# A change to a kernel

A Trainium2 kernel in raw Bass. Each change is traced through the code before it is run; then its result is given, and at the end why.

## The inputs

From the reference program:

~~~python
D_MODEL = 1024
BATCH = 1
SEQ = 256
DEPTH = 2
HEAD_DIM = 64
N_HEADS = 16
D_MIX = N_HEADS * HEAD_DIM
N_HEADS_A = 8
N_KV_A = 2
WINDOW = 128
N_HEADS_B = 4
MOBA_BLOCK = 256
MOBA_TOPK = 3
N_HEADS_C = 4
C_KV_LATENT = 128
N_IDX_HEADS = 4
IDX_DIM = 64
DSA_TOPK = 256
D_FF = 2816
N_BUCKETS = 32
MAX_DISTANCE = 128
RMS_EPS = 1e-6
Q_BLOCK = 128
A_Q = N_HEADS_A * HEAD_DIM
A_KV = N_KV_A * HEAD_DIM
B_QKV = N_HEADS_B * HEAD_DIM
C_Q = N_HEADS_C * HEAD_DIM
C_QIDX = N_IDX_HEADS * IDX_DIM
COL_SIZES = (A_Q, A_KV, A_KV, B_QKV, B_QKV, B_QKV, C_Q, C_KV_LATENT, C_QIDX, IDX_DIM, N_IDX_HEADS)
D_IN = A_Q + 2 * A_KV + 3 * B_QKV + C_Q + C_KV_LATENT + C_QIDX + IDX_DIM + N_IDX_HEADS
N_MIXERS = 2
N_CONV_LAYERS = (DEPTH + 1) // 2
N_ATTN_LAYERS = DEPTH // 2
CONV_WIDTH = 31
HEAD_DIM_2 = D_MODEL // N_HEADS
D_ATTN = N_HEADS * HEAD_DIM_2
BLOCK_Q = 128
LN_EPS = 1e-5
_first_inputs = second_inputs
_narrow_inputs = second_inputs
ATTN_WIDTH = N_HEADS * HEAD_DIM
def setup_inputs(seed=0):
    out = dict(first_inputs(seed))
    for name, value in second_inputs(seed + 1).items():
        if name != "x":
            out[name + "_2"] = value
    for name, value in third_inputs(seed + 2).items():
        if name != "x":
            out[name + "_3"] = value
    return out
def setup_inputs(seed=0):
    import zlib
    import numpy as np
    out = dict(_drawn_inputs(seed))
    spreads = {}
    factors = {'l0_attn_norm_3': 8.0,
     'l0_w_in_3': 3.757,
     'l0_cmp_pe_k_3': 8.0,
     'l0_cmp_w1_k_3': 8.0,
     'l0_cmp_w2_k_3': 8.0,
     'l0_cmp_pe_v_3': 64.0,
     'l0_cmp_w1_v_3': 8.0,
     'l0_cmp_w2_v_3': 7.749,
     'l0_w_out_3': 3.55,
     'l0_ffn_norm_3': 8.0,
     'l0_peer_wq_3': 8.0,
     'l0_peer_keys_3': 8.0,
     'l0_peer_u_3': 8.0,
     'l0_peer_v_3': 8.0,
     'l1_attn_norm_3': 8.0,
     'l1_w_in_3': 3.092,
     'l1_f_bias_3': 64.0,
     'l1_w_out_3': 3.064,
     'l1_ffn_norm_3': 22.883,
     'l1_peer_wq_3': 8.0,
     'l1_peer_keys_3': 8.0,
     'l1_peer_u_3': 8.0,
     'l1_peer_v_3': 8.0,
     'final_norm_3': 7.846}
    for name, (base, spread) in spreads.items():
        noise = np.random.default_rng([zlib.crc32(name.encode()), seed]).standard_normal(out[name].shape)
        drawn = base * np.exp(spread * noise) if base else spread * noise
        out[name] = __import__('jax').numpy.asarray(drawn.astype(out[name].dtype))
    for name, factor in factors.items():
        out[name] = (out[name] * factor).astype(out[name].dtype)
    return out
~~~

## The kernel

This version passes the check below. Parts that the changes do not touch are left out, as marked.

~~~python
import itertools
import math
from contextlib import ExitStack
import numpy as np
import concourse.bass as bass
from concourse import mybir
F32 = mybir.dt.float32
F32R = mybir.dt.float32r
U32 = mybir.dt.uint32
BF16 = mybir.dt.bfloat16
ALU = mybir.AluOpType
ACT = mybir.ActivationFunctionType
AX_X = mybir.AxisListType.X
P = 128
T = 256
TT = T // P
D = 1024
DC = D // P
# ... lines 19 to 21 left out
FF = 2816
FC = FF // P
# ... lines 24 to 34 left out
PH = 8
# ... lines 36 to 38 left out
HALF = ROUNDS // 2
# ... lines 40 to 61 left out
    half = np.float32(HD // 2)
# ... lines 63 to 89 left out
CONST_W = _at
VECTORS = [(f"ffn1_norm{l}", 8) for l in range(2)] + [(f"mix_norm{l}", 8) for l in range(2)] \
    + [(f"ffn2_norm{l}", 8) for l in range(2)] + [("final_norm", 8)] + [(f"kv_norm{l}", 1) for l in range(2)] \
    + [(f"g2_{l}_{n}", 8) for l in range(2) for n in range(3)] + [("final_g2", 8)] \
# ... lines 94 to 105 left out
HIDDEN_W = FC * 2 * T
class Signal:
    def __init__(self, ctx, nc, name, step=1):
        self.sem = ctx.enter_context(nc.semaphore(name))
        self.step, self.count, self.start = step, 0, 0
    def up(self):
        self.count += self.step
# ... lines 113 to 118 stand in the diff
    def __init__(self, nc, dram, out, ctx, plan):
        self.nc, self.dram, self.out, self.plan = nc, dram, out, plan
        self.signals = []
        at = -(-nc.sbuf_base // 64) * 64
        end = nc.sbuf_usable_end // 64 * 64
        def sbuf(name, width, dt=F32, alias=None):
            nonlocal at
            place = at if alias is None else alias
            if alias is None:
# ... lines 128 to 130 left out
        def signal(name, step=1):
            self.signals.append(Signal(ctx, nc, name, step))
            return self.signals[-1]
        psum = ctx.enter_context(nc.psum_tensor("psum", [P, 8 * BANK], F32))
        self.banks = [psum[:, i * BANK:(i + 1) * BANK] for i in range(8)]
        self.bank_pairs = [psum[:, 2 * i * BANK:2 * (i + 1) * BANK].rearrange("p (e k) -> p e k", e=2) for i in range(4)]
        places = [at + 4 * SLAB * i for i in range(RING)]
        self.slabs = [sbuf(f"slab{i}", SLAB) for i in range(RING)]
        self.low = [sbuf(f"slab_low{i}", SLAB, F32R, place) for i, place in enumerate(places)]
        self.high = [sbuf(f"slab_high{i}", SLAB, F32R) for i in range(PARTS)]
        self.x = sbuf("x", DC * T).rearrange("p (c t) -> p c t", t=T)
        self.h = sbuf("h_parts", DC * 2 * T, F32R).rearrange("p (c a t) -> p c a t", a=2, t=T)
        self.consts = sbuf("consts", CONST_W)
# ... lines 144 to 151 left out
        self.rounded, self.slab_done = signal("slab_rounded"), signal("slab_done")
        self.rest = signal("slab_rest")
        self.x_done = signal("x_done")
        self.squared, self.squares_added = signal("squared"), signal("squares_added")
        self.summed, self.meaned, self.rooted = signal("squares_summed"), signal("mean_ready"), signal("root_ready")
        self.scaled, self.h_rounded, self.h_ready = signal("scaled"), signal("h_rounded"), signal("h_ready")
        self.evacuated = signal("evacuated")
        self.dve_step, self.act_step, self.pool_step, self.pe_step = (signal(f"{e}_step") for e in ("dve", "act", "pool", "pe"))
        self.up_scaled, self.gated, self.multiplied = signal("up_scaled"), signal("gated"), signal("multiplied")
        self.up_copied, self.up_added, self.pair_done = signal("up_copied"), signal("up_added"), signal("pair_done")
# ... lines 162 to 198 left out
        self.first_pair = 0 if before in ("ffn", None) else 1
        self.sum_bank = self.banks[1 if before == "ffn" and stage != "ffn" else 7]
    def x_ready(self, j):
        if self.x_done.start == 0:
            return self.small, 32
        return self.x_done, self.x_done.start - 3 + j
    def const(self, name):
        at, width, rows = CONST_AT[name]
        return self.consts[0:rows, at:at + width]
    def vec(self, name, k=0, n=1):
        at = VEC_AT[name][0]
        return self.vectors[:, at + k:at + k + n]
# ... lines 211 to 242 left out
    v.seconds, v.both, v.acts = k.carve(2, 2, T), k.carve(2, 2, T), k.carve(2, T)
# ... lines 244 to 263 left out
        for pair in range(NP):
# ... lines 265 to 276 left out
    v.jobs = [(v.qi[:, 0:2, :], 0), (v.qi[:, 2:4, :], 0)] + [(v.q[:, 2 * j:2 * j + 2, :], 0) for j in range(4)] \
# ... lines 278 to 306 left out
    v.jobs = [(v.q[:, 2 * j:2 * j + 2, :], 0) for j in range(4)] + [(v.keys[:, 2 * j:2 * j + 2, :], 0) for j in range(4)] \
# ... lines 308 to 331 left out
    v.jobs = [(dst[:, 2 * j:2 * j + 2, :], 0) if dst is not v.v else (v.v[:, :, j * T:(j + 1) * T], T) for j in range(4) for dst in (v.q, v.keys, v.v)]
# ... lines 333 to 352 left out
    v.jobs = [("rope", v.kc, 0), ("into", v.vc, 0)]
# ... lines 354 to 396 left out
    v.firsts = k.carve(2, BATCH, P)
# ... lines 398 to 400 left out
    v.chosen, v.q, v.at = k.carve(TT, 3, NSEL), k.carve(2, T), k.carve(2, TT, TOPK, dt=U32)
    v.best, v.found, v.index = k.carve(2, 4, TOPK), k.carve(2, 4, TOPK, dt=U32), k.carve(2, 4, TOPK)
    v.part, v.ranks, v.small = k.carve(4, TOPK, dt=U32), k.carve(4, TOPK), k.carve(TT, 3, PH)
    v.tops = [v.chosen[:, i, 2, :].rearrange("p (h j) -> p h j", h=PH) for i in range(TT)]
    v.seq = peer_order()
# ... lines 406 to 422 left out
class TensorE:
    def __init__(self, k):
        self.k, self.slab = k, 0
    def take(self):
        k = self.k
        n = self.slab
        self.slab += 1
        k.nc.tensor.wait_ge(k.rest.sem, n + 1)
        return k.high[n % PARTS], k.low[n % RING]
    def product(self, out, lhs, rhs, first, last, **options):
        nc = self.k.nc
        nc.tensor.matmul(out, lhs[0], rhs[0], start=first, stop=False, **options)
        nc.tensor.matmul(out, lhs[0], rhs[1], start=False, stop=False, **options)
        return nc.tensor.matmul(out, lhs[1], rhs[0], start=False, stop=last, **options)
    def stage_enters(self, consts):
        k = self.k
        ready, value = k.x_ready(0)
        k.nc.tensor.wait_ge(ready.sem, value)
        if consts:
            k.nc.tensor.wait_ge(k.move.sem, 16)
    def x_read(self, j):
        ready, value = self.k.x_ready(j)
        self.k.nc.tensor.wait_ge(ready.sem, value)
    def norm(self, v):
        k, nc = self.k, self.k.nc
        bank = k.sum_bank
# ... lines 449 to 457 left out
    def project_slab(self, n, bank, by_token=0):
        k, nc = self.k, self.k.nc
        high, low = self.take()
        width = by_token or T
        w = [part[:, 0:DC * width].rearrange("p (k n) -> p k n", k=DC) for part in (high, low)]
        for half in range(2):
            for c in range(DC):
                if n == 0 and half == 0:
                    nc.tensor.wait_ge(k.h_ready.sem, k.h_ready.at(c + 1))
                h = k.h[:, c, 0, :], k.h[:, c, 1, :]
                cols = slice(half * P, (half + 1) * P)
                if by_token:
                    mm = self.product(bank[:, half * T:half * T + width], [part[:, cols] for part in h],
                                      [part[:, c, :] for part in w], c == 0, c == DC - 1)
                else:
                    mm = self.product(bank[:, half * T:(half + 1) * T], [part[:, c, cols] for part in w], h, c == 0, c == DC - 1)
        mm.then_inc(k.slab_done.up())
    def out_project(self, first_chunk):
        k, nc = self.k, self.k.nc
        for j in range(DC // 2):
            if j >= 2:
                nc.tensor.wait_ge(k.x_done.sem, k.x_done.at(j - 1))
            high, low = self.take()
            w = [part.rearrange("p (k n) -> p k n", k=DC) for part in (high, low)]
            bank = k.banks[j % 2]
            for half in range(2):
                for c in range(DC):
                    if j == 0 and half == 0:
                        nc.tensor.wait_ge(k.h_ready.sem, k.h_ready.at(first_chunk + c + 1))
                    cols = slice(half * P, (half + 1) * P)
                    mm = self.product(bank[:, half * T:(half + 1) * T], [part[:, c, cols] for part in w],
                                      (k.h[:, c, 0, :], k.h[:, c, 1, :]), c == 0, c == DC - 1)
            mm.then_inc(k.slab_done.up())
    def product_wide(self, out, lhs, rhs, first, last, **options):
        nc = self.k.nc
        nc.tensor.matmul(out, lhs[0], rhs, start=first, stop=False, **options)
        return nc.tensor.matmul(out[:, 0, :], lhs[1], rhs[:, 0, :], start=False, stop=last, **options)
    def ffn(self, v, first):
# ... lines 496 to 519 stand in the diff
                nc.tensor.matmul(k.banks[7][:, 0:T], k.const("ones"), v.squares[:, 0, :], start=True, stop=False)
                nc.tensor.matmul(k.banks[7][:, 0:T], k.const("ones"), v.squares[:, 1, :], start=False, stop=True).then_inc(k.summed.up())
            if f == 1 and first:
                nc.tensor.wait_ge(k.meaned.sem, k.meaned.at(1))
                self.bias_lines()
        for r in range(FC // 2):
            high, low = self.take()
            for e in range(2):
                f = 2 * r + e
                nc.tensor.wait_ge(k.hidden_ready.sem, k.hidden_ready.at(f + 1))
                for n in range(DC):
                    c = (n + 4 + 2 * k.first_pair) % DC if f == 0 else n
                    if f == 0 and n % 2 == 0:
                        nc.tensor.wait_ge(k.up_added.sem, k.up_added.at(FC - 3 + n // 2))
                    cols = slice(e * D + c * P, e * D + (c + 1) * P)
                    mm = self.product_wide(k.banks[c].rearrange("p (a t) -> p a t", a=2), (high[:, cols], low[:, cols]), k.hidden[:, f],
                                           f == 0, f == FC - 1)
                    if f == FC - 1 and c in (1, 3, 5):
                        mm.then_inc(k.pair_done.up())
            mm.then_inc(k.slab_done.up())
# ... lines 540 to 597 left out
        for n, (_, by_token) in enumerate(v.jobs):
# ... lines 599 to 633 left out
    def conv(self, v):
# ... lines 635 to 643 left out
        for m in range(CONV_ON_PE * TAPS):
            c, tap = DC - CONV_ON_PE + m // TAPS, m % TAPS
            bank = k.banks[4 + c % 2]
# ... lines 647 to 671 left out
        for n, (_, by_token) in enumerate(v.jobs):
# ... lines 673 to 675 left out
    def stick(self, v):
# ... lines 677 to 681 left out
        for part in range(2):
            for n in range(NP):
                hd = part * NP + n
                rows = slice(HD * (hd % 2), HD * (hd % 2) + HD)
                bank = k.banks[n % 2]
# ... lines 687 to 689 left out
                nc.tensor.matmul(bank[:, T:STICK_W], v.keys[rows, hd // 2, P:T], v.q[rows, hd // 2, P:T],
                                 start=True, stop=True).then_inc(k.scored.up())
            for n in range(NP):
                bank = k.banks[2 + n % 2]
                nc.tensor.wait_ge(k.masked.sem, k.masked.at(part * NP + n + 1))
                if n >= 2:
                    nc.tensor.wait_ge(k.summed_up.sem, k.summed_up.at(part * NP + n - 1))
                nc.tensor.matmul(bank[:, 0:T], k.const("later"), v.z[:, n, 0:T], start=True, stop=False, skip_group_check=True)
                nc.tensor.matmul(bank[:, P:T], k.const("ones"), v.z[:, n, T:STICK_W], start=False, stop=True, skip_group_check=True)
                nc.tensor.matmul(bank[:, T:STICK_W], k.const("later"), v.z[:, n, T:STICK_W], start=True, stop=True,
                                 skip_group_check=True).then_inc(k.suffixed.up())
            for pair in range(NP // 2):
                bank = k.banks[4 + pair % 2]
                at = part * NP // 2 + pair
                nc.tensor.wait_ge(k.powered.sem, k.powered.at(part * NP + 2 * pair + 2))
                if at >= 2:
                    nc.tensor.wait_ge(k.collected_act.sem, k.collected_act.at(at - 1))
                for e in range(2):
                    n = 2 * pair + e
                    hd = part * NP + n
                    rows = slice(HD * e, HD * e + HD)
                    nc.tensor.matmul(bank[rows, 0:T], v.v[:, 0, hd * HD:(hd + 1) * HD], v.beta[:, n, 0:T], start=True, stop=False,
                                     skip_group_check=True)
                    mm = nc.tensor.matmul(bank[rows, P:T], v.v[:, 1, hd * HD:(hd + 1) * HD], v.beta[:, n, T:STICK_W], start=False, stop=True,
                                          skip_group_check=True)
                mm.then_inc(k.valued.up())
            nc.tensor.wait_ge(k.collected_act.sem, k.collected_act.at((part + 1) * NP // 2))
        self.out_project(DC)
    def project_half(self, n, half, bank, by_token=0):
        k, nc = self.k, self.k.nc
        if half == 0:
# ... lines 721 to 730 stand in the diff
                                  [part[:, c, :] for part in w], c == 0, c == DC - 1)
            else:
                mm = self.product(bank[:, half * T:(half + 1) * T], [part[:, c, cols] for part in w], h, c == 0, c == DC - 1)
        if half == 1:
            mm.then_inc(k.slab_done.up())
    def mixed_half(self, v, j, e):
        k, nc = self.k, self.k.nc
        if e == 0:
            self.pair = self.take()
        high, low = self.pair
        nc.tensor.wait_ge(k.mixed_ready.sem, k.mixed_ready.at(2 * j + e + 1))
        mixed = v.mixed[:, 2 * j + e, 0, :], v.mixed[:, 2 * j + e, 1, :]
        for c in range(DC):
            cols = slice(e * D + c * P, e * D + (c + 1) * P)
            mm = self.product(k.banks[c // 2][:, (c % 2) * T:(c % 2 + 1) * T], (high[:, cols], low[:, cols]), mixed,
                              j == 0 and e == 0 and c % 2 == 0, j == DC // 2 - 1 and e == 1, skip_group_check=True)
        if e == 1:
            mm.then_inc(k.slab_done.up())
# ... lines 749 to 801 left out
            nc.tensor.wait_ge(k.evacuated.sem, k.evacuated.at(2 * (it["pair"] // 2) + 2))
# ... lines 803 to 836 left out
    def nsa(self, v):
# ... lines 838 to 841 left out
        for n, (kind, _, by_token) in enumerate(v.jobs):
# ... lines 843 to 861 left out
        for a in range(2):
            for g in range(2):
                for half in range(2):
                    high, low = self.take()
# ... lines 866 to 873 left out
                    mm.then_inc(k.slab_done.up())
# ... lines 875 to 950 left out
    def key_scores(self, v, hd):
        k, nc = self.k, self.k.nc
        bank = k.banks[6 + hd % 2]
# ... lines 954 to 963 left out
    def expert_up(self, r, e):
# ... lines 965 to 969 left out
        high, low = self.pair
# ... lines 971 to 974 left out
        if e == 1:
            mm.then_inc(k.slab_done.up())
    def expert_down(self, r, e):
# ... lines 978 to 981 left out
        high, low = self.pair
        at = FIRST_HIDDEN + 2 * (r % 2) + e
# ... lines 984 to 988 left out
        if e == 1:
            mm.then_inc(k.slab_done.up())
    def cross(self, v, b):
        k, nc = self.k, self.k.nc
        bank = k.banks[6 + b % 2]
# ... lines 994 to 999 left out
class ScalarE:
    def __init__(self, k):
        self.k, self.slab = k, 0
    def round_slab(self):
# ... lines 1004 to 1010 left out
        if m >= PARTS:
            nc.scalar.wait_ge(k.slab_done.sem, m - PARTS + 1)
        nc.scalar.activation(k.high[m % PARTS][:, 0:width], k.slabs[m % RING][:, 0:width], ACT.Copy).then_inc(k.rounded.up())
    def stage_enters(self, consts):
        k = self.k
        ready, value = k.x_ready(0)
        k.nc.scalar.wait_ge(ready.sem, value)
        if consts:
            k.nc.scalar.wait_ge(k.move.sem, 16)
# ... lines 1020 to 1022 left out
    def norm(self, v):
        k, nc = self.k, self.k.nc
        for j in range(DC // 2):
            ready, value = k.x_ready(j)
            nc.scalar.wait_ge(ready.sem, value)
# ... lines 1028 to 1033 left out
    def normed_input(self, v):
        k, nc = self.k, self.k.nc
        self.norm(v)
        for c in range(DC):
            nc.scalar.wait_ge(k.scaled.sem, k.scaled.at(c + 1))
            nc.scalar.activation(k.h[:, c, 0, :], v.h[:, c, :], ACT.Copy).then_inc(k.h_rounded.up())
    def out_project(self, v, collected, first):
        k, nc = self.k, self.k.nc
        for c in range(DC):
            nc.scalar.wait_ge(collected.sem, collected.at(first + c + 1))
            nc.scalar.activation(k.h[:, c, 0, :], v.o[:, c, :], ACT.Copy).then_inc(k.h_rounded.up())
        for j in range(DC // 2):
            self.round_slab()
    def evacuate(self, n, dst, bank):
        k, nc = self.k, self.k.nc
        nc.scalar.wait_ge(k.slab_done.sem, k.slab_done.at(n + 1))
        nc.scalar.activation(dst, bank, ACT.Copy).then_inc(k.evacuated.up())
    def projected(self, n, by_token):
        return self.k.banks[n % 3].rearrange("p (a t) -> p a t", a=2)[:, :, 0:by_token or T]
    def ffn(self, v, gain, first):
        k, nc = self.k, self.k.nc
        self.stage_enters(False)
        if k.slab_done.start:
            nc.scalar.wait_ge(k.slab_done.sem, k.slab_done.start)
        for c in range(DC):
            ready, value = k.x_ready(c // 2)
            nc.scalar.wait_ge(ready.sem, value)
            nc.scalar.activation(k.h[:, c, 0, :], k.x[:, c, :], ACT.Copy, scale=k.vec(gain, c)).then_inc(k.h_rounded.up())
        for j in range(DC // 2):
            nc.scalar.activation(v.square[:, 2 * j:2 * j + 2, :], k.x[:, 2 * j:2 * j + 2, :], ACT.Square).then_inc(k.squared.up())
        for tick in range(FC + 2):
# ... lines 1065 to 1079 left out
            if tick < FC:
                f = tick
                nc.scalar.wait_ge(k.slab_done.sem, k.slab_done.at(f + 1))
                if f >= 2:
                    nc.scalar.wait_ge(k.up_added.sem, k.up_added.at(f - 1))
                nc.scalar.activation(v.seconds[:, f % 2], k.bank_pairs[(f + k.first_pair) % 4][:, :, T:2 * T], ACT.Copy).then_inc(k.up_copied.up())
# ... lines 1086 to 1109 left out
                nc.scalar.activation(v.o[:, it["pair"], it["tile"] * P:(it["tile"] + 1) * P], k.banks[6 + n % 2][:, 0:P],
                                     ACT.Copy).then_inc(k.collected_act.up())
    def mixer_one(self, v, l):
# ... lines 1113 to 1120 left out
        for n, (dst, by_token) in enumerate(v.jobs):
            self.round_slab()
            self.evacuate(n, dst, self.projected(n, by_token))
            if 2 <= n <= 5:
                for m in (2 * n - 4, 2 * n - 3):
# ... lines 1126 to 1129 left out
                    nc.scalar.activation(v.relus[:, m % 2, 0:keys], k.banks[4 + m % 2][:, 0:keys], ACT.Relu, scale=0.125).then_inc(k.cut.up())
# ... lines 1131 to 1142 left out
    def conv(self, v):
# ... lines 1144 to 1146 left out
        for c in range(DC):
            self.round_slab()
            bank = k.banks[c % 3].rearrange("p (a t) -> p a t", a=2)
            nc.scalar.wait_ge(k.slab_done.sem, k.slab_done.at(c + 1))
            if c >= 2:
                nc.scalar.wait_ge(k.conv_gated.sem, k.conv_gated.at(c - 1))
            nc.scalar.activation(v.sigmoids[:, c % 2, :], bank[:, 1, :], ACT.Sigmoid, bias=k.vec("b_pw1", DC + c)).then_inc(k.conv_sigmoid.up())
        for m in range(CONV_ON_PE * TAPS):
            c, tap = DC - CONV_ON_PE + m // TAPS, m % TAPS
            if m % 3 < 2:
                if m >= 4:
                    nc.scalar.wait_ge(k.tapped.sem, k.tapped.at(m - 3))
                nc.scalar.activation(v.diagonals[:, m % 4], k.const("ident"), ACT.Copy, scale=k.vec("w_dw", c * TAPS + tap)).then_inc(k.diagonal_act.up())
            if tap == TAPS - 1:
                nc.scalar.wait_ge(k.tapped.sem, k.tapped.at(m + 1))
                nc.scalar.activation(v.v[:, c, :], k.banks[4 + c % 2][:, 0:T], ACT.Identity, bias=k.vec("b_dw", c)).then_inc(k.conv_biased.up())
# ... lines 1163 to 1168 left out
        for c in range(DC):
            nc.scalar.wait_ge(k.scaled.sem, k.scaled.at(DC + c + 1))
            nc.scalar.activation(v.v[:, c, :], v.v[:, c, :], ACT.Silu, scale=k.vec("ln_g", c), bias=k.vec("ln_b", c)).then_inc(k.conv_activated.up())
            nc.scalar.wait_ge(k.conv_activated.sem, k.conv_activated.at(c + 1))
            nc.scalar.activation(k.h[:, c, 0, :], v.v[:, c, :], ACT.Copy).then_inc(k.h_rounded.up())
# ... lines 1174 to 1179 left out
    def stick(self, v):
# ... lines 1181 to 1184 left out
        for part in range(2):
            for n in range(NP):
                nc.scalar.wait_ge(k.kept.sem, k.kept.at(part * NP + n + 1))
                nc.scalar.activation(v.ez[:, n, :], v.z[:, n, :], ACT.Abs).then_inc(k.absd.up())
            nc.scalar.wait_ge(k.absd.sem, k.absd.at((part + 1) * NP))
            for n in range(0, NP, 2):
                nc.scalar.activation(v.ez[:, n:n + 2, :], v.ez[:, n:n + 2, :], ACT.Exp, scale=-1.0).then_inc(k.exps.up())
            for n in range(0, NP, 2):
                nc.scalar.wait_ge(k.exps.sem, k.exps.at(part * NP // 2 + n // 2 + 1))
                nc.scalar.activation(v.ez[:, n:n + 2, :], v.ez[:, n:n + 2, :], ACT.Ln, bias=1.0).then_inc(k.logs.up())
            for n in range(NP):
                nc.scalar.wait_ge(k.summed_up.sem, k.summed_up.at(part * NP + n + 1))
# ... lines 1197 to 1201 left out
            nc.scalar.wait_ge(k.collected_act.sem, k.collected_act.at((part + 1) * NP // 2))
        self.out_project(v, k.collected_act, 0)
    def early_input(self, v, gain):
        k, nc = self.k, self.k.nc
        if k.slab_done.start:
            nc.scalar.wait_ge(k.slab_done.sem, k.slab_done.start)
        for c in range(DC):
            ready, value = k.x_ready(c // 2)
            nc.scalar.wait_ge(ready.sem, value)
            nc.scalar.activation(k.h[:, c, 0, :], k.x[:, c, :], ACT.Copy, scale=k.vec(gain, c)).then_inc(k.h_rounded.up())
        for j in range(DC // 2):
            nc.scalar.activation(v.square[:, 2 * j:2 * j + 2, :], k.x[:, 2 * j:2 * j + 2, :], ACT.Square).then_inc(k.squared.up())
# ... lines 1214 to 1218 left out
            nc.scalar.activation(v.o[:, it["pair"], it["tile"] * P:(it["tile"] + 1) * P], k.banks[7][:, 0:P],
                                 ACT.Copy).then_inc(k.collected_act.up())
# ... lines 1221 to 1240 left out
    def fox(self, v):
# ... lines 1242 to 1245 left out
        for tick in range(2 * len(v.jobs) + DC + 1):
# ... lines 1247 to 1249 left out
            if half == 0 and 1 <= n <= len(v.jobs) and (n - 1) % 3 != 1:
                dst, by_token = v.jobs[n - 1]
                bank = k.banks[(n - 1) % 3].rearrange("p (a t) -> p a t", a=2)
                nc.scalar.wait_ge(k.slab_done.sem, k.slab_done.at(n))
# ... lines 1254 to 1262 left out
            if tick == 4:
# ... lines 1264 to 1266 left out
                nc.scalar.activation(v.soft, v.soft, ACT.Exp, scale=-1.0).then_inc(k.exps.up())
# ... lines 1268 to 1270 left out
    def nsa(self, v):
# ... lines 1272 to 1297 left out
        nc.scalar.wait_ge(k.slab_done.sem, k.slab_done.at(len(v.jobs) + 8))
# ... lines 1299 to 1366 left out
    def activate(self, v, r):
        k, nc = self.k, self.k.nc
        nc.scalar.wait_ge(k.slab_done.sem, k.slab_done.at(v.up_at[r] + 1))
        if r >= HALF + EXTRA:
            nc.scalar.wait_ge(k.hidden_ready.sem, k.hidden_ready.at(r - HALF - EXTRA + 1))
        at = v.place[r]
        nc.scalar.activation(v.hidden[:, at:at + 2, :], k.banks[4 + r % 2].rearrange("p (e t) -> p e t", e=2), ACT.Gelu_apprx_tanh).then_inc(k.activated.up())
    def separate(self, v, r):
        k, nc = self.k, self.k.nc
        if r >= 2:
            nc.scalar.wait_ge(k.slab_done.sem, k.slab_done.at(v.down_at[r - 2] + 1))
        nc.scalar.wait_ge(k.multiplied.sem, k.multiplied.at(BATCHES * (r // HALF + 1)))
        at, place = FIRST_HIDDEN + 2 * (r % 2), v.place[r]
        nc.scalar.activation(k.hidden[:, at:at + 2, 0, :], v.hidden[:, place:place + 2, :], ACT.Copy).then_inc(k.hidden_rounded.up())
PIECES = 14
# ... lines 1382 to 1387 stand in the diff
        if m == len(k.plan):
            return
        self.slab += 1
        width = k.width(m)
        nc.vector.wait_ge(k.rounded.sem, m + 1)
        nc.vector.tensor_tensor(k.low[m % RING][:, 0:width], k.slabs[m % RING][:, 0:width], k.high[m % PARTS][:, 0:width],
                                ALU.subtract).then_inc(k.rest.up())
    def then(self, instruction):
        k = self.k
        instruction.then_inc(k.dve_step.up())
# ... lines 1398 to 1403 stand in the diff
            k.nc.vector.wait_ge(k.move.sem, 16)
    def inverse_root(self, rstd, sums, summed, n):
        k, nc = self.k, self.k.nc
# ... lines 1407 to 1410 left out
    def norm_stage(self, v, gain):
        k, nc = self.k, self.k.nc
        self.stage_enters(True)
        self.inverse_root(v.rstd, k.sum_bank[:, 0:T], 1, D)
        for c in range(DC):
            nc.vector.scalar_tensor_tensor(out=k.x[:, c, :], in0=k.x[:, c, :], scalar=k.vec(gain, c), in1=v.rstd,
                                           op0=ALU.mult, op1=ALU.mult).then_inc((k.x_done if c % 2 else k.dve_step).up())
    def normed_input(self, v, gain):
        k, nc = self.k, self.k.nc
        self.inverse_root(v.rstd, k.sum_bank[:, 0:T], 1, D)
        for c in range(DC):
            nc.vector.scalar_tensor_tensor(out=v.h[:, c, :], in0=k.x[:, c, :], scalar=k.vec(gain, c), in1=v.rstd,
# ... lines 1423 to 1425 left out
    def h_rest(self, c, src, first=0):
        k, nc = self.k, self.k.nc
        nc.vector.wait_ge(k.h_rounded.sem, k.h_rounded.at(first + c + 1))
        nc.vector.tensor_tensor(k.h[:, c, 1, :], src, k.h[:, c, 0, :], ALU.subtract).then_inc(k.h_ready.up())
    def out_project(self, v, base, bias=None):
        k, nc = self.k, self.k.nc
        for j in range(DC // 2):
            self.rest_slab()
            both = k.x[:, 2 * j:2 * j + 2, :]
            bank = k.banks[j % 2].rearrange("p (a t) -> p a t", a=2)
            nc.vector.wait_ge(k.slab_done.sem, k.slab_done.at(base + j + 1))
            if bias is None:
                nc.vector.tensor_tensor(both, bank, both, ALU.add).then_inc(k.x_done.up())
                continue
            for a in range(2):
                x = k.x[:, 2 * j + a, :]
                add = nc.vector.scalar_tensor_tensor(out=x, in0=bank[:, a, :], scalar=k.vec(bias, 2 * j + a), in1=x, op0=ALU.add, op1=ALU.add)
            add.then_inc(k.x_done.up())
# ... lines 1444 to 1463 stand in the diff
            if tick == 0:
                self.inverse_root(v.rstd, k.sum_bank[:, 0:T], 1, D)
            if tick == 1 and first:
                self.bias_lines()
            if tick >= 2:
# ... lines 1469 to 1471 left out
                nc.vector.tensor_tensor(k.hidden[:, f, 1, :], act, k.hidden[:, f, 0, :], ALU.subtract).then_inc(k.hidden_ready.up())
            if 1 <= tick <= FC:
                f = tick - 1
                both = v.both[:, f % 2]
# ... lines 1476 to 1478 left out
                nc.vector.tensor_tensor(v.acts[:, f % 2, :], both[:, 1], both[:, 0], ALU.mult).then_inc(k.multiplied.up())
            if tick < FC:
                f = tick
                both = v.both[:, f % 2]
                nc.vector.wait_ge(k.up_copied.sem, k.up_copied.at(f + 1))
                if f >= 2:
                    nc.vector.wait_ge(k.multiplied.sem, k.multiplied.at(f - 1))
                nc.vector.tensor_tensor(both, k.bank_pairs[(f + k.first_pair) % 4][:, :, 0:T], v.seconds[:, f % 2], ALU.add).then_inc(k.up_added.up())
                nc.vector.wait_ge(k.up_added.sem, k.up_added.at(f + 1))
# ... lines 1488 to 1505 stand in the diff
        nc.vector.memset(b.table[32:33, :], MASKED).then_inc(k.table_filled.up())
        nc.vector.wait_ge(k.lines_made.sem, 1)
        nc.vector.tensor_copy(b.line_a[0:8, :], k.banks[6][0:8, 0:384])
# ... lines 1509 to 1514 left out
    def attention(self, v):
        k, nc = self.k, self.k.nc
        for stage, n in attention_order(len(v.items), (SHIFT, NORMALISE, COLLECT)):
# ... lines 1518 to 1520 left out
            if stage == SHIFT:
# ... lines 1522 to 1526 left out
                nc.vector.scalar_tensor_tensor(out=p, in0=k.bank_pairs[n % 2][:, :, 0:keys], scalar=HD ** -0.5, in1=it["bias"],
# ... lines 1528 to 1551 left out
                dst = v.o[:, it["pair"], it["tile"] * P:(it["tile"] + 1) * P]
                nc.vector.wait_ge(k.valued.sem, k.valued.at(n + 1))
                if it["add"] >= 0:
                    nc.vector.wait_ge(k.collected_dve.sem, k.collected_dve.at(it["add"] + 1))
# ... lines 1556 to 1617 left out
    def conv(self, v):
# ... lines 1619 to 1623 left out
        for c in range(DC):
            self.rest_slab()
            bank = k.banks[c % 3].rearrange("p (a t) -> p a t", a=2)
# ... lines 1627 to 1647 left out
        for j in range(DC // 2):
            both = v.v[:, 2 * j:2 * j + 2, :]
            nc.vector.tensor_tensor(both, both, mean, ALU.subtract).then_inc(k.centred.up())
# ... lines 1651 to 1659 left out
    def stick(self, v):
        k, nc = self.k, self.k.nc
        self.stage_enters(True)
# ... lines 1663 to 1667 left out
        for part in range(2):
            for n in range(NP):
                nc.vector.wait_ge(k.scored.sem, k.scored.at(part * NP + n + 1))
                nc.vector.tensor_scalar(v.z[:, n, :], k.banks[n % 2][:, 0:STICK_W], HD ** -0.5, None, ALU.mult).then_inc(k.kept.up())
            for n in range(NP):
                nc.vector.wait_ge(k.logs.sem, k.logs.at(part * NP // 2 + n // 2 + 1))
                self.then(nc.vector.scalar_tensor_tensor(out=v.beta[:, n, :], in0=v.z[:, n, :], scalar=0.0, in1=v.ez[:, n, :],
                                                         op0=ALU.min, op1=ALU.subtract))
                self.then(nc.vector.tensor_tensor(v.z[:, n, :], v.beta[:, n, :], v.z[:, n, :], ALU.subtract))
                nc.vector.tensor_tensor(v.z[:, n, 0:P], v.z[:, n, 0:P], strict, ALU.mult)
                nc.vector.tensor_tensor(v.z[:, n, T:STICK_W], v.z[:, n, T:STICK_W], strict, ALU.mult).then_inc(k.masked.up())
                if n >= 1:
                    self.add_suffix(v, part, n - 1)
            self.add_suffix(v, part, NP - 1)
            nc.vector.wait_ge(k.collected_act.sem, k.collected_act.at((part + 1) * NP // 2))
# ... lines 1683 to 1685 left out
    def add_suffix(self, v, part, m):
        k, nc = self.k, self.k.nc
        nc.vector.wait_ge(k.suffixed.sem, k.suffixed.at(part * NP + m + 1))
# ... lines 1689 to 1698 stand in the diff
        nc.vector.tensor_scalar(v.rstd, k.banks[7][:, 0:T + TT], 1.0 / D, EPS, ALU.mult, ALU.add).then_inc(k.meaned.up())
        nc.vector.wait_ge(k.rooted.sem, k.rooted.at(1))
        nc.vector.reciprocal(v.rstd, v.rstd).then_inc(k.rooted.up())
        nc.vector.wait_ge(k.rooted.sem, k.rooted.at(2))
        self.then(nc.vector.tensor_scalar(v.scales, v.rstd[:, T:T + TT], HD ** -0.5, None, ALU.mult))
    def shift(self, v, tick):
        k, nc = self.k, self.k.nc
        for n in starting(v, tick - 1):
# ... lines 1707 to 1714 left out
            nc.vector.scalar_tensor_tensor(out=p, in0=k.bank_pairs[2][:, :, 0:keys], scalar=it["scale"], in1=it["bias"],
# ... lines 1716 to 1742 left out
    def mixed_rest(self, v, tick):
        k, nc = self.k, self.k.nc
        for n in starting(v, tick - 4):
            it = v.items[n]
            if it["tile"] == 1:
                nc.vector.wait_ge(k.mixed_rounded.sem, k.mixed_rounded.at(it["pair"] + 1))
                nc.vector.tensor_tensor(v.mixed[:, it["pair"], 1, :], v.o[:, it["pair"], :], v.mixed[:, it["pair"], 0, :],
# ... lines 1750 to 1756 stand in the diff
        for tick in range(2 * len(v.jobs) + DC + 1):
            n, half = tick // 2, tick % 2
            self.shift(v, tick)
# ... lines 1760 to 1774 left out
            if tick == 4:
                nc.vector.wait_ge(k.gates_made.sem, k.gates_made.at(2))
                self.then(nc.vector.tensor_tensor(v.f, k.banks[3][0:NH, 0:T], v.rstd[0:NH, 0:T], ALU.mult))
                nc.vector.tensor_scalar(v.f, v.f, k.vec("f_bias")[0:NH, :], None, ALU.add).then_inc(k.kept.up())
            if half == 0 and 1 <= n <= len(v.jobs) and (n - 1) % 3 == 1:
                bank = k.banks[(n - 1) % 3].rearrange("p (a t) -> p a t", a=2)
                nc.vector.wait_ge(k.slab_done.sem, k.slab_done.at(n))
                nc.vector.tensor_tensor(v.jobs[n - 1][0], bank, v.rstd[:, 0:T].unsqueeze(1).to_broadcast([P, 2, T]), ALU.mult).then_inc(k.columns_scaled.up())
            if tick == 5:
                nc.vector.wait_ge(k.logs.sem, k.logs.at(1))
                self.then(nc.vector.scalar_tensor_tensor(out=v.f, in0=v.f, scalar=0.0, in1=v.soft, op0=ALU.min, op1=ALU.subtract))
                at = CONST_AT["ones"][0]
                ones = k.consts[0:NH, at:at + 1].to_broadcast([NH, T])
# ... lines 1788 to 1794 stand in the diff
        self.normed_input(v, "l0_attn_norm")
        sin = k.const("sin").unsqueeze(1).to_broadcast([P, 2, T])
        turns = 0
        for n, (kind, dst, _) in enumerate(v.jobs):
            self.rest_slab()
            if kind == "into":
                continue
# ... lines 1802 to 1821 left out
        for a in range(2):
            for g in range(2):
                whole = v.blocks[:, a, g, :].rearrange("p (l c) -> p l c", c=NCMP)
                nc.vector.wait_ge(k.blocks_rounded.sem, k.blocks_rounded.at(2 * a + g + 1))
                nc.vector.tensor_tensor(v.parted[a][:, g, :, 1, :], whole, v.parted[a][:, g, :, 0, :], ALU.subtract).then_inc(k.blocks_ready.up())
# ... lines 1827 to 1832 left out
        for i in range(TT):
# ... lines 1834 to 1843 left out
            nc.vector.tensor_tensor(sv, sv, v.cmp_stats[:, i, 0, :].unsqueeze(2).to_broadcast([P, NH, 16]), ALU.subtract).then_inc(k.cmp_shifted.up())
# ... lines 1845 to 1858 left out
    def peer(self, v, l):
# ... lines 1860 to 1863 left out
        slabs, done = PH + HALF, 0
        for n in range(slabs):
            self.rest_slab()
            due = PIECES * PH * max(n - 1, 0) // (slabs - 3)
            for _ in itertools.islice(pieces, max(due - done, 0)):
                done += 1
        for _ in pieces:
# ... lines 1871 to 1893 left out
                if BATCHES + b + 2 < 2 * BATCHES:
                    self.one_hots(v, BATCHES + b + 2)
        for r in range(HALF, ROUNDS):
# ... lines 1897 to 1903 stand in the diff
            cut = slice(8 * half, 8 * half + 8)
            for r in range(n):
                got = nc.vector.max(values(r, cut), rows(r))
# ... lines 1907 to 1916 left out
    def choose(self, v, hd):
# ... lines 1918 to 1922 left out
        for i in range(TT):
            pair = nc.vector.tensor_tensor(
# ... lines 1925 to 1930 left out
        halves = v.part.rearrange("p (i a) j -> p i a j", a=2)
        nc.vector.tensor_scalar(halves[:, :, 0, :], v.at[:, b], 4, None, ALU.logical_shift_right)
        self.then(nc.vector.tensor_scalar(halves[:, :, 1, :], v.at[:, b], 15, None, ALU.bitwise_and))
        self.then(nc.vector.tensor_copy(v.ranks, v.part))
# ... lines 1935 to 1948 left out
    def weigh(self, v):
# ... lines 1950 to 1953 left out
        for i in range(TT):
            nc.vector.tensor_tensor(v.tops[i], v.tops[i], v.small[:, i, 2, :].unsqueeze(2).to_broadcast([P, PH, TOPK]), ALU.subtract).then_inc(k.gate_shifted.up())
# ... lines 1956 to 1962 left out
        half, t0 = b // BATCHES, b % BATCHES * BATCH
# ... lines 1964 to 1975 left out
    def multiply(self, v, b):
        k, nc = self.k, self.k.nc
        half, t0 = b // BATCHES, b % BATCHES * BATCH
# ... lines 1979 to 1983 left out
        for first, place, n in runs:
            rows = v.hidden[:, place:place + n, t0:t0 + BATCH]
            done = nc.vector.tensor_tensor(rows, gates[:, first:first + n, :], rows, ALU.mult)
        done.then_inc(k.multiplied.up())
    def separate(self, v, r):
        k, nc = self.k, self.k.nc
        at, place = FIRST_HIDDEN + 2 * (r % 2), v.place[r]
        nc.vector.wait_ge(k.hidden_rounded.sem, k.hidden_rounded.at(r + 1))
        nc.vector.tensor_tensor(k.hidden[:, at:at + 2, 1, :], v.hidden[:, place:place + 2, :], k.hidden[:, at:at + 2, 0, :],
                                ALU.subtract).then_inc(k.hidden_ready.up())
class GpSimd:
    def __init__(self, k):
        self.k = k
    def stage_enters(self, consts):
        k = self.k
        ready, value = k.x_ready(0)
        k.nc.gpsimd.wait_ge(ready.sem, value)
        if consts:
            k.nc.gpsimd.wait_ge(k.move.sem, 16)
# ... lines 2003 to 2034 left out
    def conv(self, v):
# ... lines 2036 to 2038 left out
        for m in range(CONV_ON_PE * TAPS):
            c, tap = DC - CONV_ON_PE + m // TAPS, m % TAPS
            if m % 3 == 2:
                if m >= 4:
                    nc.gpsimd.wait_ge(k.tapped.sem, k.tapped.at(m - 3))
                nc.gpsimd.tensor_scalar(v.diagonals[:, m % 4], k.const("ident"), k.vec("w_dw", c * TAPS + tap), None, ALU.mult).then_inc(k.diagonal_pool.up())
# ... lines 2045 to 2058 left out
        for n, (kind, dst, _) in enumerate(v.jobs):
# ... lines 2060 to 2071 left out
class SyncE:
    def __init__(self, k):
        self.k = k
    def load_slabs(self):
        k, nc = self.k, self.k.nc
        for m, (name, j) in enumerate(k.plan):
            if m >= RING:
                nc.sync.wait_ge(k.slab_done.sem, m - RING + 1)
            nc.sync.dma_start(k.slabs[m % RING][:, 0:k.width(m)], k.dram[name][j]).then_inc(k.arrived[m % RING].up(), 16)
    def store(self):
        k, nc = self.k, self.k.nc
        nc.sync.wait_ge(k.x_done.sem, k.x_done.count)
        nc.sync.dma_start(k.out, k.x).then_inc(k.stored.up(), 16)
        nc.sync.wait_ge(k.stored.sem, k.stored.count)
def program(nc, dram, out, ctx, stages):
# ... lines 2087 to 2091 left out
    nc.gpsimd.dma_start(k.consts, dram["consts"]).then_inc(k.move.up(), 16)
    sp.load_slabs()
    for _ in range(AHEAD):
        act.round_slab()
        dve.rest_slab()
    before = None
    for stage, *args in stages:
        k.begin(stage, before)
        before = stage
# ... lines 2101 to 2140 left out
        if stage == "fox":
            v = fox_views(k)
            pe.fox(v)
# ... lines 2144 to 2149 stand in the diff
    for stage, *args in stages:
        if stage == "ffn":
            plan += [(args[1], f) for f in range(FC)] + [(args[2], r) for r in range(FC // 2)]
        if stage == "peer":
# ... lines 2154 to 2188 left out
def layout(i):
    a = {}
    a["x"] = np.ascontiguousarray(i["x"][0].T.reshape(DC, P, T).transpose(1, 0, 2))
    consts = np.zeros((P, CONST_W), np.float32)
    for name, (at, width, rows) in CONST_AT.items():
        consts[0:rows, at:at + width] = CONST[name]
    a["consts"] = consts
    vec = {}
# ... lines 2197 to 2207 left out
        vec[n] = columns(i[src][0])
# ... lines 2209 to 2225 left out
        up = i["w_kv_up_c"][l]
# ... lines 2227 to 2281 left out
~~~

## The check

Each version is built for the chip and then run in the instruction-level simulator with its race detector on. The run must end, and the outputs must be finite and agree with the reference within bounds. A version can fail by a data race, a semaphore race, a deadlock, NaN or inf, wrong values, a read of memory that it has not written, or a refusal by the build. The simulator fills memory that was never written with NaN and refuses most reads of bytes that still belong to an earlier tile.

## Change 1, to the kernel above

~~~diff
--- before.py
+++ after.py
@@ -113,6 +113,8 @@
         return self.sem
     def at(self, n):
         return self.start + n * self.step
+    def later(self, n):
+        self.count += n * self.step
 class Views:
     pass
 class Machine:
@@ -496,24 +498,33 @@
         k, nc = self.k, self.k.nc
         self.stage_enters(False)
         for f in range(FC):
-            high, low = self.take()
-            w = [part.rearrange("p (a k n) -> p a k n", a=2, k=DC) for part in (high, low)]
+            if f >= 2:
+                w = [part.rearrange("p (a k n) -> p a k n", a=2, k=DC) for part in self.take()]
             at = (f + k.first_pair) % 4
             pair = k.bank_pairs[at].rearrange("p e (a t) -> p e a t", a=2)
             if f >= 4:
                 nc.tensor.wait_ge(k.up_added.sem, k.up_added.at(f - 3))
             else:
-                self.x_read(3 if k.first_pair and at == 0 else at)
+                self.x_read(3 if k.first_pair and at == 0 or f >= 2 else at)
             if f < 4 and at == 3:
                 nc.tensor.wait_ge(k.meaned.sem, k.meaned.at(1))
                 if first:
                     nc.tensor.wait_ge(k.lines_copied.sem, 1)
-            for a in range(2):
+            if f == 0:
+                firsts = [[part.rearrange("p (a k n) -> p a k n", a=2, k=DC) for part in self.take()] for _ in range(2)]
+                pairs = [k.bank_pairs[g + k.first_pair].rearrange("p e (a t) -> p e a t", a=2) for g in range(2)]
                 for c in range(DC):
-                    if f == 0 and a == 0:
-                        nc.tensor.wait_ge(k.h_ready.sem, k.h_ready.at(c + 1))
-                    mm = self.product_wide(pair[:, a], [part[:, a, c, :] for part in w], k.h[:, c], c == 0, c == DC - 1)
-            mm.then_inc(k.slab_done.up())
+                    nc.tensor.wait_ge(k.h_ready.sem, k.h_ready.at(c + 1))
+                    for g in range(2):
+                        for a in range(2):
+                            mm = self.product_wide(pairs[g][:, a], [part[:, a, c, :] for part in firsts[g]], k.h[:, c], c == 0, c == DC - 1)
+                        if c == DC - 1:
+                            mm.then_inc(k.slab_done.up())
+            if f >= 2:
+                for a in range(2):
+                    for c in range(DC):
+                        mm = self.product_wide(pair[:, a], [part[:, a, c, :] for part in w], k.h[:, c], c == 0, c == DC - 1)
+                mm.then_inc(k.slab_done.up())
             if f == 0:
                 nc.tensor.wait_ge(k.squares_added.sem, k.squares_added.at(3))
                 nc.tensor.wait_ge(k.move.sem, 16)
@@ -721,10 +732,17 @@
             self.pair = self.take()
         width = by_token or T
         w = [part[:, 0:DC * width].rearrange("p (k n) -> p k n", k=DC) for part in self.pair]
+        if n == 0:
+            for c in range(DC) if half == 0 else ():
+                nc.tensor.wait_ge(k.h_ready.sem, k.h_ready.at(c + 1))
+                for a in range(2):
+                    mm = self.product(bank[:, a * T:(a + 1) * T], [part[:, c, a * P:(a + 1) * P] for part in w], (k.h[:, c, 0, :], k.h[:, c, 1, :]),
+                                      c == 0 and a == 0, c == DC - 1, skip_group_check=True)
+            if half == 0:
+                mm.then_inc(k.slab_done.up())
+            return
         cols = slice(half * P, (half + 1) * P)
         for c in range(DC):
-            if n == 0 and half == 0:
-                nc.tensor.wait_ge(k.h_ready.sem, k.h_ready.at(c + 1))
             h = k.h[:, c, 0, :], k.h[:, c, 1, :]
             if by_token:
                 mm = self.product(bank[:, half * T:half * T + width], [part[:, cols] for part in h],
@@ -1382,6 +1400,11 @@
 class VectorE:
     def __init__(self, k):
         self.k, self.slab = k, 0
+        self.finish = lambda j: None
+    def finish_x(self):
+        for j in range(DC // 2):
+            self.finish(j)
+        self.finish = lambda j: None
     def rest_slab(self):
         k, nc = self.k, self.k.nc
         m = self.slab
@@ -1398,6 +1421,8 @@
         k.nc.vector.wait_ge(k.dve_step.sem, k.dve_step.count)
     def stage_enters(self, consts):
         k = self.k
+        if consts:
+            self.finish_x()
         ready, value = k.x_ready(0)
         k.nc.vector.wait_ge(ready.sem, value)
         if consts:
@@ -1444,20 +1469,19 @@
     def split_mixed(self, v):
         for c in range(DC):
             self.h_rest(c, v.o[:, c, :], DC)
-    def add_down(self, scale, slabs):
-        k, nc = self.k, self.k.nc
-        nc.vector.wait_ge(k.slab_done.sem, k.slab_done.at(slabs))
-        for j in range(DC // 2):
+    def add_down(self, slabs):
+        k, nc = self.k, self.k.nc
+        all_done = k.slab_done.at(slabs)
+        def finish(j):
             both = k.x[:, 2 * j:2 * j + 2, :]
-            nc.vector.scalar_tensor_tensor(out=both, in0=k.banks[j].rearrange("p (a t) -> p a t", a=2), scalar=scale, in1=both,
-                                           op0=ALU.mult, op1=ALU.add).then_inc(k.x_done.up())
+            if j == 0:
+                nc.vector.wait_ge(k.slab_done.sem, all_done)
+            nc.vector.tensor_tensor(both, k.banks[j].rearrange("p (a t) -> p a t", a=2), both, ALU.add).then_inc(k.x_done.sem)
+        self.finish = finish
+        k.x_done.later(DC // 2)
     def ffn(self, v, gain, first):
         k, nc = self.k, self.k.nc
-        self.stage_enters(False)
-        for c in range(DC):
-            nc.vector.wait_ge(k.h_rounded.sem, k.h_rounded.at(c + 1))
-            nc.vector.scalar_tensor_tensor(out=k.h[:, c, 1, :], in0=k.x[:, c, :], scalar=k.vec(gain, c), in1=k.h[:, c, 0, :],
-                                           op0=ALU.mult, op1=ALU.subtract).then_inc(k.h_ready.up())
+        self.early_input(gain)
         for tick in range(FC + 2):
             if tick < FC:
                 self.rest_slab()
@@ -1488,18 +1512,21 @@
                 nc.vector.tensor_tensor(both, both, v.rstd.unsqueeze(1).to_broadcast([P, 2, T]), ALU.mult).then_inc(k.up_scaled.up())
         for r in range(FC // 2):
             self.rest_slab()
-        for j in range(DC // 2):
+        pair_done, all_done = [k.pair_done.at(j + 1) for j in range(3)], k.slab_done.at(FC + FC // 2)
+        def finish(j):
             both = k.x[:, 2 * j:2 * j + 2, :]
             if j < 3:
-                nc.vector.wait_ge(k.pair_done.sem, k.pair_done.at(j + 1))
+                nc.vector.wait_ge(k.pair_done.sem, pair_done[j])
             else:
-                nc.vector.wait_ge(k.slab_done.sem, k.slab_done.at(FC + FC // 2))
+                nc.vector.wait_ge(k.slab_done.sem, all_done)
             for a in range(2):
                 add = nc.vector.scalar_tensor_tensor(out=both, in0=k.bank_pairs[j][:, :, a * T:(a + 1) * T], scalar=0.5, in1=both,
                                                      op0=ALU.mult, op1=ALU.add)
                 if a == 0:
                     self.then(add)
-            add.then_inc(k.x_done.up())
+            add.then_inc(k.x_done.sem)
+        self.finish = finish
+        k.x_done.later(DC // 2)
     def bias_lines(self):
         k, nc = self.k, self.k.nc
         b = k.bias_views
@@ -1689,10 +1716,16 @@
         nc.vector.tensor_tensor(v.beta[:, m, :], k.banks[2 + m % 2][:, 0:STICK_W], v.beta[:, m, :], ALU.add).then_inc(k.summed_up.up())
     def early_input(self, gain):
         k, nc = self.k, self.k.nc
+        ready, value = k.x_ready(0)
+        if ready is not k.x_done:
+            nc.vector.wait_ge(ready.sem, value)
         for c in range(DC):
+            if c % 2 == 0:
+                self.finish(c // 2)
             nc.vector.wait_ge(k.h_rounded.sem, k.h_rounded.at(c + 1))
             nc.vector.scalar_tensor_tensor(out=k.h[:, c, 1, :], in0=k.x[:, c, :], scalar=k.vec(gain, c), in1=k.h[:, c, 0, :],
                                            op0=ALU.mult, op1=ALU.subtract).then_inc(k.h_ready.up())
+        self.finish = lambda j: None
     def early_root(self, v):
         k, nc = self.k, self.k.nc
         nc.vector.wait_ge(k.summed.sem, k.summed.at(1))
@@ -1750,7 +1783,6 @@
                                         ALU.subtract).then_inc(k.mixed_ready.up())
     def fox(self, v):
         k, nc = self.k, self.k.nc
-        self.stage_enters(False)
         self.early_input("l1_attn_norm")
         nc.vector.wait_ge(k.small.sem, k.small.at(1))
         nc.vector.tensor_tensor(v.w_f, v.w_f, k.vec("l1_attn_norm", 0, DC).unsqueeze(2).to_broadcast([P, DC, NH]), ALU.mult).then_inc(k.gates_made.up())
@@ -1788,7 +1820,7 @@
                 nc.vector.tensor_tensor_scan(v.c, ones, v.f, 0.0, ALU.mult, ALU.add).then_inc(k.opened.up())
             self.normalise(v, tick)
             self.mixed_rest(v, tick)
-        self.add_down(1.0, len(v.jobs) + DC // 2)
+        self.add_down(len(v.jobs) + DC // 2)
     def nsa(self, v):
         k, nc = self.k, self.k.nc
         self.stage_enters(True)
@@ -1897,7 +1929,7 @@
             if r + 1 < ROUNDS:
                 self.separate(v, r + 1)
             self.rest_slab()
-        self.add_down(1.0, len(v.seq))
+        self.add_down(len(v.seq))
     def top16(self, rows, values, where, n):
         nc = self.k.nc
         for half in range(2):
@@ -2144,6 +2176,7 @@
             act.fox(v)
             dve.fox(v)
             pool.fox(v)
+    dve.finish_x()
     sp.store()
 def plan_of(stages):
     plan = []
~~~

### Trace

1. Hunks in order.
 - `Signal.later(n)`: raises `count` with no instruction attached.
 - `TensorE.ffn`: two slabs are taken at f=0, and their products are interleaved by chunk c over `pairs[0]` and `pairs[1]`. The loop from f=2 keeps the old shape. The `x_read` argument changes.
 - `project_half`: job 0 runs entirely at half 0, with one `start` for its bank.
 - `VectorE`: new `finish` and `finish_x`; `stage_enters(True)` runs `finish_x`.
 - `add_down` and the end of `ffn`: the additions into x become closures, and `x_done.later(4)` counts them ahead.
 - `early_input`: calls `finish(c // 2)` at even c. `ffn` uses it in place of `stage_enters(False)` and the old loop; `fox`, which already called it, only loses `stage_enters(False)`.
 - Two `add_down` callers drop the scale. `dve.finish_x()` runs before `store`.

2. Counting of `x_done`. Formerly four `up()` calls occurred in the stage. Now `later(DC // 2)` adds 4 to the count and each `finish` increments the bare `.sem` once. The default step is 1, so the totals agree. The next stage's `x_ready(j)` is `start - 3 + j`, and `start` includes the 4. So j=0 is met by finish(0) and j=3 by finish(3). The thresholds `pair_done[j]` and `all_done` are computed before the next `begin`, so a moved `start` does not alter them. This count holds.

3. Can the deferral starve ScalarE? For c=0, ScalarE waits `x_ready(0)`. VectorE issues finish(0) first and then waits `h_rounded.at(1)`. At c=2, ScalarE waits for finish(1), and VectorE issues it before waiting `h_rounded.at(3)`. At c=6, finish(3) comes before the wait for 7. No cycle. finish(0) depends only on the previous down product, which TensorE has already queued.

4. Is the first stage safe with no finish? `x_done.start == 0` gives `self.small, 32`. `early_input` tests `ready is not k.x_done` and waits there. The default lambda does nothing. Later stages read x after finish(j) has incremented `x_done`. ScalarE's h_rounded copy waits for that value and VectorE waits for that copy, so the read of x in `scalar_tensor_tensor` is ordered too.

5. `project_half` job 0. The bank holds [0:256] for a=0 and [256:512] for a=1, one 2 KiB bank in all. At c=0, a=0 the first matmul has `start=True`, which clears the bank's bits; a=1 has start False and finds clear bits, so it overwrites. The Trainium skill's PSUM page gives this as a valid idiom for groups on disjoint columns. For c=1..7 both halves accumulate. `slab_done` rises once, at half 0, and half 1 returns. Sum: correct.

6. `fox` after `add_down`: finish(j) reads `k.banks[j]`. Job 0's bank is not printed at the call, though readers use `banks[(n - 1) % 3]`, so it is bank 0. TensorE writes it after `h_ready.at(1)`, which follows finish(0), the reader of bank 0. Job 1 goes to bank 1 after job 0 has passed `h_ready.at(8)`, hence after finish(3). Closed by the full set of h_ready waits.

7. `TensorE.ffn` with `first_pair = 1`, following a mixer that ends in `out_project`. Those stages use banks 0 and 1 and add at once. f=0 writes `bank_pairs[1]` and `bank_pairs[2]`, banks 2 to 5. No deferred reader of them exists there.

8. `TensorE.ffn` with `first_pair = 0`. `begin` gives this for `before in ("ffn", None)`, and the line `before == "ffn" and stage != "ffn"` treats ffn directly after ffn as a real case. Vectors `ffn1_norm`, `mix_norm`, `ffn2_norm` for two layers fit ffn2 of layer 0 followed by ffn1 of layer 1; the stage list itself is left out.
 At f=0, at=0: `x_read(3 if k.first_pair and at == 0 or f >= 2 else at)` evaluates to `x_read(0)`, meaning only finish(0) has completed.
 `pairs` is `bank_pairs[0]` (banks 0,1) and `bank_pairs[1]` (banks 2,3).
 At c=0 TensorE waits `h_ready.at(1)`, writes pair 0 for g=0, then writes pair 1 for g=1 with `first` true.

9. Who still reads pair 1? The preceding ffn's finish(1) reads `k.bank_pairs[1][:, :, a * T:(a + 1) * T]` for a=0 and a=1. VectorE's order is: finish(0), h rest c=0 (h_ready 1), h rest c=1 (h_ready 2), then finish(1) at c=2. TensorE's first write to banks 2,3 needs h_ready 1 only. The old code had `x_read(1)` before f=1, and its VectorE had completed every x addition before the first h_ready. Now `x_read(1)` is reached at f=1, where no product is issued any more (`if f >= 2`).

10. Does another wait close it? `stage_enters` waits `x_ready(0)`: finish(0) only. `take()` waits `rest` for the stage's slabs 0 and 1. VectorE rests slabs AHEAD in front, so with AHEAD at least 2 both were rested in the previous stage and order nothing here. With AHEAD of 1, slab 1's rest would come at tick 0, after `early_input`, and would order everything. The value is not printed. The prologue `for _ in range(AHEAD)` and the chunk-by-chunk interleaving make sense only for 2 or more. The gap therefore most likely stays open.

11. What happens in it? A start=True matmul on banks 2,3 runs unordered with a VectorE read of the same banks and partitions. The skill's PSUM page calls this a PSUM collision, and the bytes overlap as well. If the write lands first, x would also receive wrong sums, but the unordered access is met first.

12. Other pairs in the same transition. Pair 2 (f=2) has `x_read(3)`, and c=7 has passed h_ready 8. Pair 3 and bank 7's sums follow h_ready 8 too, after finish(3). Within pair 0, finish(0)'s second addition carries the `x_done` increment and is waited. Only pair 1 is exposed.

13. `stage_enters(True)` with `finish_x`: norm, stick and nsa run all four finishes before their own waits. The call sites in the other mixers and in peer are left out. `dve.finish_x()` before `store` supplies the last increments if any remain.

14. Weighing: counting, deadlock, bits and job 0 trace correctly. The forecast is a data race on banks 2,3 between finish(1) of one ffn and the interleaved f=1 product of the next. It rests on ffn following ffn and on AHEAD exceeding 1, both strongly suggested by printed lines.

Verdict before the run: it fails with a data race (chance of passing: 17 in 100).

### Result

The version failed with a data race.

~~~text
PsumBankConflict: PSUM bank conflict (core 0): PE WRITE(psum) and the earlier DVE READ(psum) both use PSUM bank 2, partitions 0-31, and nothing orders them: the earlier instruction is DVE instruction #489 and engine PE is only synchronized with DVE instructions through #487.
Prior Instruction I-7966 : DVE TensorScalarPtr wait:S[pair_done]>=5 out=[dt.float32@x_60_set+512:[[2048, 128], [1, 512]]] in=[dt.float32@psum_set+1024:[[4096, 128], [512, 2], [1, 256]], 0.5, dt.float32@x_60_set+512:[[2048, 128], [1, 512]]] op0=AluOpType.mult reverse0=False op1=AluOpType.add reverse1=False apply_transpose=False is_tensor_scalar_addr=False is_scalar_tensor_tensor=True is_tensor_tensor_scan=False negate_second_output=False  update:S[dve_step]++1
Current Instruction I-6540 :  PE Matmult out=[dt.float32@psum_set+1024:[[4096, 128], [1, 512]]] in=[dt.float32r@h_parts_61_set:[[4096, 128], [1, 512]], dt.float32r@slab_high0_57_set:[[2048, 128], [1, 128]]] start_tensor_calc=True stop_tensor_calc=False tile_size=(128, 128) tile_position=(0, 0) 
~~~

## Trying a fix

Step 9 found it: the prior DVE read, with `pair_done` at 5, is the deferred `finish(1)`; the PE write to bank 2 opens `pairs[1]`. PE knows DVE through #487, not #489. Step 7 overlooks `add_down`, whose finishes 2 and 3 read banks 2 and 3.

~~~diff
--- before.py
+++ after.py
@@ -517,4 +517,6 @@
                     nc.tensor.wait_ge(k.h_ready.sem, k.h_ready.at(c + 1))
                     for g in range(2):
+                        if c == 0:
+                            self.x_read(3 if k.first_pair else g)
                         for a in range(2):
                             mm = self.product_wide(pairs[g][:, a], [part[:, a, c, :] for part in firsts[g]], k.h[:, c], c == 0, c == DC - 1)
~~~

After an ffn, g=1 waits for `finish(1)`, whose last addition carries `x_done`; with `first_pair` 1 all four finishes precede banks 2 to 5. VectorE's finishes need ScalarE's copies and older products, never these new ones, so no cycle appears, and no count changes. The remaining risk is a second conflict in left-out parts of the mixers or in memory reused while x is still being finished. Chance of passing: 80 in 100.

The patched version passed the check.

The run confirms that the added waits order what this program executes, on the simulator only, since the patched version was not run on a chip. After an ffn, `x_read(1)` cures the fault; pair 1's first products, and the products of chunk 1 queued behind them, no longer overlap finish(1). The wait for all four finishes when `first_pair` is 1 is not proven: whether an `ffn` follows `fox` or `peer` is left out. After `add_down` it is needed for banks 2 and 3; after `out_project` it adds no order, because `h_ready` 1 already follows those additions.

## Why change 1 failed

The rule that decides the case, from the message and the Trainium skill's PSUM page, is that accesses of two engines to one bank and quadrant must be ordered. Before the change, `VectorE.ffn` ran after every deferred-to-be addition had been issued, so its first `h_ready` covered them all, and `x_read(1)` stood before pair 1's products. By that page a chip could be harmed: if the two accesses coincide, the collision raises an error and corrupts reads.

The trace in hindsight. The forecast of failure was right, and steps 8 to 11 decided it: `first_pair` 0, pair 1 written after `h_ready` 1, finish(1) issued only at c=2.

Step 7 is incomplete as written. It takes up only an `ffn` with `first_pair` 1 after a mixer that ends in `out_project`, and says that no deferred reader exists on banks 2 to 5 there. `fox` and `peer` end in `add_down`, whose finish(2) and finish(3) read banks 2 and 3. If an `ffn` follows either of them, the same slip occurs there, with pair 0 of the two exposed. The stage order is left out, and the reported conflict is not that case, because its reader belongs to an `ffn`.

Two premises of the forecast rested on left-out lines. Step 8 assumed an `ffn` directly after an `ffn`, which the message confirms. Step 10 guessed that AHEAD exceeds 1, and the message fits that: with AHEAD of 1 the second `take()` would have waited for a VectorE increment issued after finish(1). Step 6's placement of job 0 in bank 0 also rests on an unprinted call.

To carry over. When a PSUM drain is deferred into the next stage and that stage's first products are interleaved over several banks, check for each bank, and for each kind of stage that may come before, that the wait ahead of its first write is met only by the increment of that bank's last drain, by a later one on a compute or drain instruction of the draining engine, or by one that another engine makes after it has waited for either.
